# A change to a kernel

A Trainium2 kernel in Tile for eight cores. Each change is traced through the code before it is run; then its result is given, and at the end why.

## The inputs

From the reference program:

~~~python
D_MODEL = 1024
BATCH = 1
SEQ = 1024
DEPTH = 1
D_CONV = D_MODEL
CONV_WIDTH = 3
N_HEADS = 16
HEAD_DIM = 64
D_ATTN = N_HEADS * HEAD_DIM
ATTN_PATTERNS = ((128, 1), (512, 4), (2048, 16))
QB = 128
IN_COLS = 4 * D_CONV + 4 * D_ATTN + 2 * D_MODEL
EPS = 1e-6
kernel_name = "hybrid_gated_shortconv_dilated_alibi_attn"
_drawn_inputs = setup_float32
def setup_float32(seed: int = 0) -> dict:
    key = jax.random.key(0)
    ks = jax.random.split(key, 10)
    f32 = jnp.float32
    x = jax.random.normal(ks[0], (BATCH, SEQ, D_MODEL), f32)
    norm_g = 1.0 + 0.02 * jax.random.normal(ks[1], (DEPTH, D_MODEL), f32)
    w_in = jax.random.normal(ks[2], (DEPTH, D_MODEL, IN_COLS), f32) * D_MODEL ** -0.5
    b_merge = 0.01 * jax.random.normal(ks[3], (DEPTH, 2 * D_MODEL), f32)
    conv_w = jax.random.normal(ks[4], (DEPTH, CONV_WIDTH, D_CONV), f32) * CONV_WIDTH ** -0.5
    w_out_conv = jax.random.normal(ks[5], (DEPTH, D_CONV, D_MODEL), f32) * D_CONV ** -0.5
    w_out_attn = jax.random.normal(ks[6], (DEPTH, D_ATTN, D_MODEL), f32) * D_ATTN ** -0.5
    w_o = jax.random.normal(ks[7], (DEPTH, D_MODEL, D_MODEL), f32) * D_MODEL ** -0.5
    final_g = 1.0 + 0.02 * jax.random.normal(ks[8], (D_MODEL,), f32)
    return {"x": x, "norm_g": norm_g, "w_in": w_in, "b_merge": b_merge,
            "conv_w": conv_w, "w_out_conv": w_out_conv, "w_out_attn": w_out_attn,
            "w_o": w_o, "final_g": final_g}
def setup_float32(seed=0):
    import zlib
    import numpy as np
    out = dict(_drawn_inputs(seed))
    spreads = {}
    factors = {'norm_g': 3.994, 'b_merge': 29.547, 'final_g': 8.952}
    for name, (base, spread) in spreads.items():
        noise = np.random.default_rng([zlib.crc32(name.encode()), seed]).standard_normal(out[name].shape)
        drawn = base * np.exp(spread * noise) if base else spread * noise
        out[name] = __import__('jax').numpy.asarray(drawn.astype(out[name].dtype))
    for name, factor in factors.items():
        out[name] = (out[name] * factor).astype(out[name].dtype)
    return out
def setup_inputs():
    return {k: jnp.asarray(v).astype(jnp.bfloat16) for k, v in setup_float32(0).items()}
~~~

## The kernel

This version passes the check below.

~~~python
import numpy as np
import concourse.bass as bass
from concourse import mybir
from concourse.masks import make_identity
from concourse.libnrt import PhysicalAddress
from concourse.replica_groups import get_dma_mask_from_physical
AF = mybir.ActivationFunctionType
ALU = mybir.AluOpType
BF = mybir.dt.bfloat16
F32 = mybir.dt.float32
G8 = [list(range(8))]
EPS = 1e-6
NEG = -1.0e30
AGROUPS = (((0, 4), (4, 8)), ((0, 8),))
BGROUPS = (((1, 4), (4, 8)), ((0, 4), (4, 8)))
PIECES = ((0, 1), (1, 2), (2, 4), (4, 6), (6, 8))
ALL = ("core_a", "core_b", "hbm")
ORDER = (3, 2, 1, 0, 7, 6, 5, 4)
ARRIVE = {6: 13.8, 7: 15.3, 2: 18.4, 0: 19.8, 3: 21.5, 1: 22.9, 8: 24.5, 9: 25.9}
LAT = 0.13
DBG = 0
XA = 656
GSEM = ((18, 8), (19, 9))
TWO = ("mm", "lg0", "lg1", "p0", "p1", "pts0", "pts1", "th3")
class Op:
    pass
class Sched:
    def __init__(self, slots):
        self.ops, self.free = [], {r: [0.0] * n for r, n in slots.items()}
    def op(self, eng, dur, fn, deps=(), at=0.0, prio=0.0, acq=(), rel=()):
        o = Op()
        o.eng, o.dur, o.fn, o.at, o.prio, o.acq, o.rel = eng, dur, fn, at, prio, acq, list(rel)
        o.deps = [d for d in deps if d is not None]
        o.n, o.end = len(self.ops), None
        self.ops.append(o)
        return o
    def hold(self, slot, o):
        self.free[slot].pop()
        o.rel.append(slot)
    def emit(self, clock):
        todo = list(self.ops)
        while todo:
            best = None
            for eng, now in clock.items():
                ready = []
                for o in todo:
                    if o.eng != eng or any(d.end is None for d in o.deps) or any(not self.free[r] for r in o.acq):
                        continue
                    t = max([o.at] + [d.end + (LAT if d.eng != eng else 0.0) for d in o.deps])
                    t = max([t] + [min(self.free[r]) + LAT for r in o.acq])
                    ready.append((t, o))
                if not ready:
                    continue
                first = min(t for t, _ in ready)
                start = max(first, now if eng != "NET" else 0.0)
                _, _, t, o = min((o.prio, o.n, t, o) for t, o in ready if t <= start + 1e-9)
                start = max(t, start)
                if best is None or (start, o.n) < best[:2]:
                    best = (start, o.n, o)
            start, _, o = best
            for r in o.acq:
                self.free[r].remove(min(self.free[r]))
            o.end = start + o.dur
            if o.eng != "NET":
                clock[o.eng] = o.end
            for r in o.rel:
                self.free[r].append(o.end)
            todo.remove(o)
            if DBG: print("%8.3f %7.3f %s %s" % (start, o.dur, o.eng, o.prio))
            if o.fn is not None:
                o.fn()
        return clock
def input_shard_spec():
    return {"conv_w": (None, None, ALL), "x": (None, ALL, None)}
def _tables():
    q = np.arange(128)[:, None]
    j = np.arange(1024)[None, :]
    delta = q + 896 - j
    c = np.zeros(delta.shape, np.int64)
    for window, d in ((128, 1), (512, 4), (2048, 16)):
        c += (delta >= 0) & (delta % d == 0) & (delta <= window)
    logc = np.where(c > 0, np.log(np.maximum(c, 1).astype(np.float64)), NEG).astype(np.float32)
    slopes = np.exp2(-8.0 * np.arange(1, 17) / 16).astype(np.float32)
    sl = np.zeros((128, 16), np.float32)
    sl[:, :] = -slopes[None, :]
    pair = (np.arange(128)[:, None] % 32 == np.arange(128)[None, :] % 32).astype(np.float32)
    return logc, sl, pair
def kernel(tc, ins, outs):
    nc = tc.nc
    logc_np, sl_np, pair_np = _tables()
    logc_d = nc.inline_tensor(logc_np)
    sl_d = nc.inline_tensor(sl_np)
    pair_d = nc.inline_tensor(pair_np)
    x, w_in = ins["x"][0], ins["w_in"][0]
    out = outs[0][0]
    with (
        tc.sbuf_pool(name="const", bufs=1) as cp,
        tc.sbuf_pool(name="work", bufs=2) as wp,
        tc.psum_pool(name="pp", bufs=2) as pp,
        tc.psum_pool(name="ps", bufs=1) as ps,
    ):
        uh = [cp.tile([128, 8, b - a, 128], BF, name=f"uh{i}") for i, (a, b) in enumerate(PIECES)]
        rb = [cp.tile([128, 8, 64], BF, name=f"rb{i}") for i in range(2)]
        ra = [cp.tile([128, 8, 64], BF, name=f"ra{i}") for i in range(2)]
        rg = [[cp.tile([128, 8, 64], BF, name=f"rg{i}{t}") for t in range(2)] for i in range(2)]
        od = nc.dram_tensor("o_all", [2, 2, 8, 32, 1024], BF)[:, :, :, :, :]
        xd = nc.dram_tensor("x_all", [1024, 1024], BF)[:, :]
        with tc.collective(
            replica_groups=G8,
            shared_outs=[t[:] for t in (*uh, *rb, *ra, *rg[0], *rg[1])] + [xd, od],
            sems=22,
        ) as cc:
            with tc.manual_schedule():
                _body(tc, nc, cc, cp, wp, pp, ps, ins, x, w_in, out, pair_d, sl_d, logc_d, uh, rb, ra, rg, xd, od)
def _body(tc, nc, cc, cp, wp, pp, ps, ins, x, w_in, out, pair_d, sl_d, logc_d, uh, rb, ra, rg, xd, od):
    xo = cp.tile([128, 1024], BF, name="xo")
    nc.sync.dma_start(out=xo[:, 0:XA], in_=x[:, 0:XA])
    nc.scalar.dma_start(out=xo[:, XA:1024], in_=x[:, XA:1024])
    mhalf = cp.tile([128, 1], F32, name="mhalf")
    nc.vector.memset(mhalf[:], -0.5)
    epst = cp.tile([128, 1], F32, name="epst")
    nc.vector.memset(epst[:], EPS)
    tiny = cp.tile([128, 1], F32, name="tiny")
    nc.scalar.activation(tiny[:], mhalf[:], AF.Sqrt, scale=-1.0)
    grow = cp.tile([8, 128], BF, name="grow")
    nc.scalar.dma_start(out=grow[:], in_=ins["norm_g"][0].rearrange("(k p) -> k p", k=8))
    warm = cp.tile([128, 512], BF, name="warm")
    nc.gpsimd.memset(warm[:], 0.0)
    idn = cp.tile([128, 128], BF, name="idn")
    make_identity(nc, idn[:])
    pid = nc.sync.partition_id()
    wvz = cp.tile([128, 8, 256], BF, name="wvz")
    wst = {g: cp.tile([128, 8, 128], BF, name=f"w{g}")[:] for g in (0, 1, 2, 3, 4, 5, 8, 9)}
    wst[6] = wvz[:, :, 0:128]
    wst[7] = wvz[:, :, 128:256]
    def load_w(g):
        return nc.sync.dma_start(
            out=wst[g],
            in_=w_in[:, bass.ds(pid * 128 + g * 1024, 128)].rearrange("(k p) c -> p k c", p=128),
        )
    load_w(4)
    load_w(5)
    xr = cp.tile([128, 1024], BF, name="xr")
    nc.gpsimd.memset(xr[0:64, :], 0.0)
    xq = [cp.tile([128, 256], BF, name=f"xq{c}") for c in range(2)]
    pair = cp.tile([128, 128], F32, name="pair")
    wps = pp.tile([128, 512], F32, name="mm")
    def warm_up(n):
        for _ in range(n):
            nc.tensor.matmul(wps[:], warm[:, 0:128], warm[:], start=True, stop=True)
    ss = cp.tile([128, 2], F32, name="ss")
    rs = cp.tile([128, 1], F32, name="rs")
    junk = wp.tile([128, 1024], BF, name="junk", tag="p0")
    warm_up(4)
    nc.scalar.activation(junk[:, 0:XA], xo[:, 0:XA], AF.Square, scale=1.0 / 32, accum_out=ss[:, 0:1])
    nc.vector.tensor_tensor_reduce(
        junk[:, XA:1024], xo[:, XA:1024], xo[:, XA:1024], 1.0 / 1024, EPS, ALU.mult, ALU.add, ss[:, 1:2]
    )
    nc.scalar.activation(rs[:], ss[:, 0:1], AF.Sqrt, bias=ss[:, 1:2])
    nc.vector.reciprocal(rs[:], rs[:])
    gps = ps.tile([128, 8], BF, name="o")
    nc.tensor.transpose(gps[:], grow[:], idn[0:8, 0:8])
    gf = cp.tile([128, 8], F32, name="gf")
    nc.scalar.copy(gf[:], gps[:])
    warm_up(1)
    xs = cp.tile([128, 1024], BF, name="xs")
    tps, uss = [], []
    def norm(j):
        cs = slice(PIECES[j][0] * 128, PIECES[j][1] * 128)
        nc.vector.tensor_scalar(xs[:, cs], xo[:, cs], rs[:], None, ALU.mult)
    norm(0)
    norm(1)
    for j, (k0, k1) in enumerate(PIECES):
        tp = ps.tile([128, k1 - k0, 128], BF, name=("pt", "s0", "s1", "o", "pt")[j])
        us = cp.tile([128, k1 - k0, 128], BF, name=f"us{j}")
        for k in range(k0, k1):
            nc.tensor.transpose(tp[:, k - k0, :], xs[:, k * 128 : (k + 1) * 128], idn[:])
        warm_up(1 if j < 4 else 2)
        if j in (1, 2):
            norm(j + 2)
        for k in range(k0, k1):
            if j in (0, 2, 4):
                nc.vector.tensor_scalar(us[:, k - k0, :], tp[:, k - k0, :], gf[:, k : k + 1], None, ALU.mult)
            else:
                nc.scalar.activation(us[:, k - k0, :], tp[:, k - k0, :], AF.Copy, scale=gf[:, k : k + 1])
        if j == 0:
            norm(2)
        sem = cc.sems[j] if j < 4 else cc.sems[20]
        inc = cc.remote_dma_broadcast_einops(uh[j][:], us[:], remote_sem=sem, repeat="R p k s -> S p R k s")
        cc.wait_inc(sem, inc, acquire=[uh[j][:]])
        if j == 2:
            nc.gpsimd.memset(wvz[:, 0:1, 0:2], 0.0)
            load_w(6)
        if j == 4:
            nc.gpsimd.memset(wvz[:, 0:1, 128:130], 0.0)
            load_w(7)
    nsl = cp.tile([128, 2], F32, name="nsl")
    nc.sync.dma_start(out=nsl[:], in_=sl_d[:, bass.ds(pid * 2, 2)])
    logc = cp.tile([128, 1024], F32, name="logc")
    nc.sync.dma_start(out=logc[:], in_=logc_d[:, :])
    load_w(2)
    load_w(0)
    cw = cp.tile([128, 3], BF, name="cw")
    nc.sync.dma_start(out=cw[:], in_=ins["conv_w"][0].rearrange("t p -> p t"))
    load_w(3)
    load_w(1)
    bm = cp.tile([128, 2], BF, name="bm")
    for t in range(2):
        nc.sync.dma_start(
            out=bm[:, t : t + 1],
            in_=ins["b_merge"][0][bass.ds(pid * 128 + t * 1024, 128)].rearrange("(p o) -> p o", o=1),
        )
    load_w(8)
    load_w(9)
    wo = []
    for n in ("w_out_attn", "w_out_conv"):
        t = cp.tile([128, 8, 1024], BF, name=n)
        nc.sync.dma_start(out=t[:], in_=ins[n][0].rearrange("(k p) e -> p k e", p=128))
        wo.append(t)
    woa, woc = wo
    wof = cp.tile([128, 8, 1024], BF, name="w_o")
    fg = cp.tile([128, 256], BF, name="fg")
    for q in range(4):
        nc.sync.dma_start(
            out=fg[q * 32 : (q + 1) * 32, :],
            in_=ins["final_g"][q * 256 : (q + 1) * 256].unsqueeze(0).broadcast_to((32, 256)),
        )
    nc.sync.dma_start(out=pair[:], in_=pair_d[:, :])
    pid2 = nc.partition_id([mybir.EngineType.SP, mybir.EngineType.Activation])
    delta = wp.tile([128, 1024], F32, name="lg0")
    nc.gpsimd.iota(delta[:], [[-1, 1024]], base=896, channel_multiplier=1, allow_small_or_imprecise_dtypes=True)
    def ut(k, r0, r1):
        j = next(j for j, (a, b) in enumerate(PIECES) if a <= k < b)
        return uh[j][:, r0:r1, k - PIECES[j][0], :]
    sc = Sched({t: 2 if t in TWO else 1 for t in ("s0", "s1", "pt", "o", *TWO)})
    op = sc.op
    def psum(tag, shape, dt=F32):
        return (pp if tag == "mm" else ps).tile(shape, dt, name=tag)
    qT = cp.tile([128, 1024], BF, name="qT")
    kT = cp.tile([128, 1024], BF, name="kT")
    pq = ps.tile([128, 1024], F32, name="s0")
    pk = ps.tile([128, 1024], F32, name="s1")
    for k0, k1 in PIECES:
        for p, g in ((pq, 4), (pk, 5)):
            for hf in range(2):
                for k in range(k0, k1):
                    nc.tensor.matmul(
                        p[:, hf * 512 : (hf + 1) * 512],
                        wst[g][:, k, :],
                        ut(k, hf * 4, hf * 4 + 4),
                        start=k == 0,
                        stop=k == 7,
                    )
    def qk_evict(hf):
        hc = slice(hf * 512, (hf + 1) * 512)
        return (
            op("DVE", 0.6, lambda: nc.vector.tensor_copy(kT[:, hc], pk[:, hc]), at=15.2),
            op("ACT", 0.48, lambda: nc.scalar.activation(qT[:, hc], pq[:, hc], AF.Copy, scale=0.125), at=14.3),
        )
    ev0, ev1 = qk_evict(0), qk_evict(1)
    sc.hold("s0", ev1[1])
    sc.hold("s1", ev1[0])
    vb = cp.tile([128, 8, 128], BF, name="vb")
    sz = cp.tile([128, 8, 128], BF, name="sz")
    expset = op("ACT", 1.3, None, deps=[ev0[1], ev1[1]])
    def seq_unit(w, i0, at, prio):
        box = []
        def part(j):
            if j == 0:
                box.append(psum("mm", [128, 4, 128]))
            for k in range(8):
                nc.tensor.matmul(
                    box[0][:, j, :],
                    ut(k, i0 + j, i0 + j + 1).rearrange("p r s -> p (r s)"),
                    w[:, k, :],
                    start=k == 0,
                    stop=k == 7,
                )
        last = None
        for j in range(4):
            last = op("PE", 0.526, lambda j=j: part(j), deps=[last], at=at, prio=prio, acq=["mm"] if j == 0 else [])
        return last, box
    def unit(g, hf, prio):
        box = []
        def part(k0):
            if k0 == 0:
                box.append(psum("mm", [128, 512]))
            for k in range(k0, k0 + 2):
                nc.tensor.matmul(
                    box[0][:], wst[g][:, k, :], ut(k, hf * 4, hf * 4 + 4), start=k == 0, stop=k == 7
                )
        last = None
        for k0 in range(0, 8, 2):
            last = op(
                "PE", 0.526, lambda k0=k0: part(k0), deps=[last], at=ARRIVE[g], prio=prio, acq=["mm"] if k0 == 0 else []
            )
        return last, box
    v_done = {}
    sz_done = {}
    def v_unit(i0):
        pe, box = seq_unit(wst[6], i0, ARRIVE[6], 1)
        v_done[i0] = op("DVE", 0.6, lambda: nc.vector.tensor_copy(vb[:, i0 : i0 + 4, :], box[0][:]), deps=[pe], rel=["mm"], prio=1)
    def za_unit(i0, prio):
        pe, box = seq_unit(wst[7], i0, ARRIVE[7], prio)
        th = []
        def tanh():
            th.append(wp.tile([128, 4, 128], BF, name="th", tag="th3"))
            nc.scalar.activation(th[0][:], box[0][:], AF.Tanh, scale=0.5)
        t = op("ACT", 0.48, tanh, deps=[pe, expset], prio=prio, acq=["th3"])
        sz_done[i0] = op(
            "DVE",
            0.6,
            lambda: nc.vector.scalar_tensor_tensor(sz[:, i0 : i0 + 4, :], th[0][:], 1.0, box[0][:], ALU.add, ALU.mult),
            deps=[t],
            rel=["mm", "th3"],
            prio=prio,
        )
    v_unit(0)
    v_unit(4)
    za_unit(0, 3)
    za_unit(4, 30)
    bias = [None, None]
    def make_bias(h):
        bias[h] = cp.tile([128, 1024], F32, name=f"bias{h}")
        nc.vector.scalar_tensor_tensor(bias[h][:], delta[:], nsl[:, h : h + 1], logc[:], ALU.mult, ALU.add)
    b_done = [op("DVE", 1.2, lambda h=h: make_bias(h), at=16.9, prio=2) for h in range(2)]
    u = cp.tile([128, 1026], BF, name="u")
    nc.gpsimd.memset(u[:, 0:2], 0.0)
    cwf = cp.tile([128, 3], F32, name="cwf")
    cw_done = op("DVE", 0.07, lambda: nc.vector.tensor_copy(cwf[:], cw[:]), at=21.0, prio=29)
    bmh = cp.tile([128, 2], F32, name="bmh")
    bm_done = op("DVE", 0.07, lambda: nc.vector.tensor_scalar(bmh[:], bm[:], 0.5, None, ALU.mult), at=25.0, prio=29)
    recv = {}
    u_done = []
    def conv(hf, prio):
        b0 = hf * 512
        cgs, cv, th2, szc = [], [], [], []
        def e_cg():
            cgs.append(wp.tile([128, 512], BF, name="cgs"))
            nc.scalar.copy(cgs[0][:], bcg[0][:])
        def e_xc():
            nc.vector.tensor_tensor(u[:, 2 + b0 : 514 + b0], bxc[0][:], cgs[0][:], ALU.mult)
        def tap0():
            cv.append(wp.tile([128, 512], F32, name="cv"))
            nc.gpsimd.tensor_scalar(cv[0][:], u[:, b0 : b0 + 512], cwf[:, 0:1], None, ALU.mult)
        def tap(t):
            nc.vector.scalar_tensor_tensor(
                cv[0][:], u[:, b0 + t : b0 + t + 512], cwf[:, t : t + 1], cv[0][:], ALU.mult, ALU.add
            )
        def e_th():
            th2.append(wp.tile([128, 512], F32, name="th2"))
            nc.scalar.activation(th2[0][:], bzc[0][:], AF.Tanh, scale=0.5)
        def e_zc():
            szc.append(wp.tile([128, 512], F32, name="szc"))
            nc.vector.scalar_tensor_tensor(szc[0][:], th2[0][:], 1.0, bzc[0][:], ALU.add, ALU.mult)
        sa = cp.tile([128, 512], BF, name=f"sa{hf}")
        def e_bg():
            nc.vector.scalar_tensor_tensor(szc[0][:], szc[0][:], 0.5, bbg[0][:], ALU.mult, ALU.mult)
        def e_sa():
            nc.vector.tensor_tensor(sa[:], szc[0][:], cv[0][:], ALU.mult)
        def send():
            inc = cc.remote_dma_broadcast_einops(
                ra[hf][:], sa[:], remote_sem=cc.sems[6 + hf], rearrange="R p (S s) -> S p R s"
            )
            cc.wait_inc(cc.sems[6 + hf], inc, acquire=[ra[hf][:]])
        pcg, bcg = unit(2, hf, prio)
        o1 = op("ACT", 0.48, e_cg, deps=[pcg, expset], rel=["mm"], prio=prio)
        pxc, bxc = unit(0, hf, prio)
        o2 = op("DVE", 0.6, e_xc, deps=[pxc, o1, *u_done], rel=["mm"], prio=prio)
        u_done.append(o2)
        o3 = op("POOL", 1.6, tap0, deps=[o2, cw_done], prio=prio)
        o4 = op("DVE", 0.66, lambda: tap(1), deps=[o3], prio=prio + 1)
        o5 = op("DVE", 0.66, lambda: tap(2), deps=[o4], prio=prio + 1)
        pzc, bzc = unit(3, hf, prio)
        o6 = op("ACT", 0.48, e_th, deps=[pzc, expset], prio=prio)
        o7 = op("DVE", 0.6, e_zc, deps=[o6], rel=["mm"], prio=prio)
        pbg, bbg = unit(1, hf, prio)
        o8 = op("DVE", 0.6, e_bg, deps=[pbg, o7], rel=["mm"], prio=prio)
        o9 = op("DVE", 0.6, e_sa, deps=[o8, o5], prio=prio)
        o10 = op("POOL", 0.2, send, deps=[o9], prio=prio)
        recv["a", hf] = op("NET", 3.0, None, deps=[o10])
    tanhs = []
    def gates(hf, prios):
        done = []
        for t in (1, 0):
            prio = prios[t]
            sg = cp.tile([128, 512], BF, name=f"sg{hf}{t}")
            pe, box = unit(8 + t, hf, prio)
            th3 = []
            def tanh(t=t, th3=th3, box=box):
                th3.append(wp.tile([128, 512], BF, name="th3"))
                nc.scalar.activation(th3[0][:], box[0][:], AF.Tanh, bias=bmh[:, t : t + 1], scale=0.5)
            def fin(sg=sg, th3=th3):
                nc.vector.tensor_scalar(sg[:], th3[0][:], 0.5, 0.5, ALU.mult, ALU.add)
            def send(t=t, sg=sg):
                sem = cc.sems[GSEM[hf][t]]
                inc = cc.remote_dma_broadcast_einops(
                    rg[hf][t][:], sg[:], remote_sem=sem, rearrange="R p (S s) -> S p R s"
                )
                cc.wait_inc(sem, inc, acquire=[rg[hf][t][:]])
            o1 = op("ACT", 0.6, tanh, deps=[pe, expset, bm_done], rel=["mm"], acq=["th3"], prio=prio)
            tanhs.append(o1)
            o2 = op("DVE", 0.25, fin, deps=[o1], rel=["th3"], prio=prio)
            done.append(op("POOL", 0.2, send, deps=[o2], prio=prio))
            recv["g", hf, t] = op("NET", 3.0, None, deps=[done[-1]])
        return done
    ogT = cp.tile([128, 8, 128], BF, name="ogT")
    ogs = {0: [], 1: []}
    def attend(qb, prio):
        n = (qb + 1) * 128
        i0 = qb // 4 * 4
        s, p, pts = [None, None], [None, None], [None, None]
        st = {}
        def qk():
            for c0 in range(0, n, 512):
                for h in range(2):
                    hs = slice(h * 64, (h + 1) * 64)
                    if c0 == 0:
                        s[h] = psum(f"s{h}", [128, 1024])
                    c1 = min(c0 + 512, n)
                    nc.tensor.matmul(s[h][:, c0:c1], qT[hs, qb * 128 : n], kT[hs, c0:c1], start=True, stop=True)
        def mx(h):
            st["lg", h] = wp.tile([128, 1024], F32, name=f"lg{h}")
            st["m", h] = cp.tile([128, 1], F32, name=f"m{h}_{qb}")
            nc.vector.tensor_tensor_reduce(
                st["lg", h][:, :n],
                s[h][:, :n],
                bias[h][:, 896 - qb * 128 : 1024],
                -1.0,
                3.0e38,
                ALU.add,
                ALU.min,
                st["m", h][:],
            )
        def ex(h):
            p[h] = wp.tile([128, 1024], BF, name=f"p{h}")
            st["den", h] = cp.tile([128, 1], F32, name=f"den{h}_{qb}")
            nc.scalar.activation(
                p[h][:, :n], st["lg", h][:, :n], AF.Exp, bias=st["m", h][:], scale=-1.0, accum_out=st["den", h][:]
            )
        def rd(h):
            st["rden", h] = cp.tile([128, 1], F32, name=f"rden{h}_{qb}")
            nc.vector.reciprocal(st["rden", h][:], st["den", h][:])
        def tr(h):
            st["pt", h] = psum("pt", [128, 1024], BF)
            for kb in range(qb + 1):
                ks = slice(kb * 128, (kb + 1) * 128)
                nc.tensor.transpose(st["pt", h][:, ks], p[h][:, ks], idn[:])
        def cpy(h):
            pts[h] = wp.tile([128, 1024], BF, name=f"pts{h}")
            (nc.vector.tensor_copy, nc.scalar.copy)[h](pts[h][:, :n], st["pt", h][:, :n])
        def pv(h):
            if h == 0:
                st["o"] = psum("o", [128, 128])
            hs = slice(h * 64, (h + 1) * 64)
            for kb in range(qb + 1):
                ks = slice(kb * 128, (kb + 1) * 128)
                nc.tensor.matmul(st["o"][:, hs], pts[h][:, ks], vb[:, kb, hs], start=kb == 0, stop=kb == qb)
        def scale(h):
            if h == 0:
                st["og"] = cp.tile([128, 128], BF, name=f"og_{qb}")
            hs = slice(h * 64, (h + 1) * 64)
            nc.vector.scalar_tensor_tensor(
                st["og"][:, hs], st["o"][:, hs], st["rden", h][:], sz[:, qb, hs], ALU.mult, ALU.mult
            )
        def out_t():
            st["ot"] = psum("o", [128, 128], BF)
            nc.tensor.transpose(st["ot"][:], st["og"][:], idn[:])
        def out_c():
            nc.scalar.activation(ogT[:, qb, :], st["ot"][:], AF.Copy, scale=0.5)
        k = n / 1024
        o_qk = op("PE", 0.11 + 0.526 * k, qk, deps=[*ev0, *ev1], prio=prio, acq=["s0", "s1"])
        o_ex, o_rd, o_pv = [], [], []
        o_mx = [
            op("DVE", 0.07 + 1.07 * k, lambda h=h: mx(h), deps=[o_qk, b_done[h]], prio=prio, rel=[f"s{h}"], acq=[f"lg{h}"])
            for h in range(2)
        ]
        o_cp = []
        for h in range(2):
            o_ex.append(op("ACT", 0.28 + 0.85 * k, lambda h=h: ex(h), deps=[o_mx[h], expset], prio=prio, acq=[f"p{h}"], rel=[f"lg{h}"]))
            o_rd.append(op("DVE", 0.08, lambda h=h: rd(h), deps=[o_ex[h]], prio=prio))
            o_tr = op("PE", 0.526 * k, lambda h=h: tr(h), deps=[o_ex[h]], prio=prio, acq=["pt"], rel=[f"p{h}"])
            o_cp.append(
                op(
                    ("DVE", "ACT")[h],
                    (0.07 + 0.53 * k, 0.06 + 0.85 * k)[h],
                    lambda h=h: cpy(h),
                    deps=[o_tr],
                    prio=prio,
                    rel=["pt"],
                    acq=[f"pts{h}"],
                )
            )
        for h in range(2):
            o_pv.append(
                op(
                    "PE",
                    0.01 + 0.265 * k,
                    lambda h=h: pv(h),
                    deps=[o_cp[h], v_done[0], v_done[i0], *o_pv],
                    prio=prio,
                    acq=["o"] if h == 0 else [],
                    rel=[f"pts{h}"],
                )
            )
        o_sc = []
        for h in range(2):
            o_sc.append(
                op(
                    "DVE",
                    0.2,
                    lambda h=h: scale(h),
                    deps=[o_rd[h], o_pv[1], sz_done[i0], *o_sc],
                    prio=prio,
                    rel=["o"] if h == 1 else [],
                )
            )
        o_t = op("PE", 0.066, out_t, deps=o_sc, prio=prio - 0.5, acq=["o"])
        ogs[qb // 4].append(op("ACT", 0.16, out_c, deps=[o_t], prio=prio - 0.5, rel=["o"]))
    for i, qb in enumerate(ORDER):
        attend(qb, 4 + i)
    def send_attn(hf):
        inc = cc.remote_dma_broadcast_einops(
            rb[hf][:],
            ogT[:, hf * 4 : hf * 4 + 4, :].rearrange("p a b -> p (a b)"),
            remote_sem=cc.sems[4 + hf],
            rearrange="R p (S s) -> S p R s",
        )
        cc.wait_inc(cc.sems[4 + hf], inc, acquire=[rb[hf][:]])
    for hf in range(2):
        o1 = op("POOL", 0.2, lambda hf=hf: send_attn(hf), deps=ogs[hf], prio=0)
        recv["b", hf] = op("NET", 3.0, None, deps=[o1])
        if hf == 0:
            sent_a = o1
    def send_x():
        inc = cc.remote_dma_broadcast_einops(xd, xo[:], remote_sem=cc.sems[21], repeat="R p f -> S (R p) f")
        cc.wait_inc(cc.sems[21], inc, acquire=[xd])
        nc.sync.dma_start(out=xr[64:128, :], in_=xd[bass.ds(pid * 64 + 512, 64), :])
        for c in range(2):
            for q in range(4):
                nc.sync.dma_start(
                    out=xq[c][q * 32 : (q + 1) * 32, :],
                    in_=xd[bass.ds(pid * 64 + c * 32, 32), q * 256 : (q + 1) * 256],
                )
    def load_wo():
        nc.gpsimd.memset(wof[:, 0:1, 0:2], 0.0)
        nc.sync.dma_start(out=wof[:], in_=ins["w_o"][0].rearrange("(k p) e -> p k e", p=128))
    recv["x"] = op("NET", 9.0, None, deps=[op("POOL", 0.2, send_x, deps=[sent_a], prio=0)])
    conv(0, 40)
    g0 = gates(0, (45, 44))
    op("POOL", 0.2, load_wo, deps=g0, prio=45)
    conv(1, 50)
    gates(1, (51, 51))
    mgs, gas = {}, {}
    def y_piece(hf, r0, rn, w, src, t, c, tag, deps, at, prio, fine=None):
        box = []
        rows = slice(r0, r0 + rn)
        d = 0.526 * rn / 64
        def part(m0):
            if m0 == c or fine:
                box.append(psum(tag if m0 == c else fine, [128, 4, rn]))
            for m_ in range(m0, m0 + 2):
                for k in range(8):
                    nc.tensor.matmul(
                        box[-1][:, m_ - c, :],
                        w[:, k, m_ * 128 : (m_ + 1) * 128],
                        src[:, k, rows],
                        start=k == 0,
                        stop=k == 7,
                    )
        def gate(j0=0, j1=4):
            if j0 == 0:
                gas[hf, r0, c, t] = cp.tile([128, 4, rn], F32, name=f"g{t}{c}")
            js = slice(j0, j1)
            nc.vector.tensor_tensor(
                gas[hf, r0, c, t][:, js, :], box[j0 // 2 if fine else 0][:, js, :], rg[hf][t][:, c + j0 : c + j1, rows], ALU.mult
            )
        def merge(j0=0, j1=4):
            if j0 == 0:
                mgs[hf, r0, c] = cp.tile([128, 4, rn], BF, name=f"mg{c}")
            js = slice(j0, j1)
            nc.vector.tensor_tensor(
                mgs[hf, r0, c][:, js, :], gas[hf, r0, c, 1][:, js, :], gas[hf, r0, c, 0][:, js, :], ALU.add
            )
        o1 = op("PE", d, lambda: part(c), deps=deps, at=at, prio=prio, acq=[tag])
        o2 = op("PE", d, lambda: part(c + 2), deps=[o1], prio=prio, acq=[fine] if fine else [])
        if fine:
            return [
                op(
                    "DVE",
                    0.2,
                    lambda f=f, j=j: f(j, j + 2),
                    deps=[(o1, o2)[j // 2], recv["g", hf, t]],
                    prio=prio + i * 0.1,
                    rel=[] if i else [fine if j else tag],
                )
                for j in (0, 2)
                for i, f in enumerate((gate, merge))
            ][-1]
        e = 0.07 + 0.27 * rn / 64
        o3 = op("DVE", e, gate, deps=[o2, recv["g", hf, t]], prio=prio, rel=[tag])
        return op("DVE", e, merge, deps=[o3], prio=prio) if t == 0 else o3
    def y_rows(hf, r0, rn, tags, prios):
        a0 = y_piece(hf, r0, rn, woa, rb[hf], 1, 0, tags[0], [recv["b", hf]], 32.9, prios[0])
        a1 = y_piece(hf, r0, rn, woa, rb[hf], 1, 4, tags[1], [recv["b", hf], a0], 32.9, prios[0])
        c0 = y_piece(hf, r0, rn, woc, ra[hf], 0, 0, tags[2], [recv["a", hf], a0], 39.2, prios[1])
        c1 = y_piece(hf, r0, rn, woc, ra[hf], 0, 4, tags[3], [recv["a", hf], a1], 39.2, prios[1], "s0" if hf else None)
        return c0, c1
    def z_rows(hf, tz, tp, mdone, mg, prios, zero):
        yos, done, zs, sums, weighed = [], [], [], [], []
        fs = [cp.tile([128, 2], F32, name=f"fs{hf}")] if hf == 0 else [cp.tile([128, 1], F32, name=f"fs{hf}{c}") for c in range(2)]
        fr = [cp.tile(list(f.shape), F32, name=f"fr{hf}{c}") for c, f in enumerate(fs)]
        def finish(i, cs, deps):
            pf = []
            def pairs():
                pf.append(psum(tp[i], list(fs[i].shape)))
                nc.tensor.matmul(pf[0][:], pair[:], fs[i][:], start=True, stop=True)
            def last(c, j):
                nc.vector.tensor_scalar(yos[c][:], zgs[c][:], fr[i][:, j : j + 1], None, ALU.mult)
            p = 1 + i
            o5 = op("PE", 0.24, pairs, deps=deps, prio=p, acq=[tp[i]])
            o6 = op("ACT", 0.2, lambda: nc.scalar.activation(fr[i][:], pf[0][:], AF.Sqrt, bias=epst[:]), deps=[o5, sq_set], prio=p, rel=[tp[i]])
            o7 = op("DVE", 0.08, lambda: nc.vector.reciprocal(fr[i][:], fr[i][:]), deps=[o6], prio=p)
            for j, c in enumerate(cs):
                done.append(op("DVE", 0.3, lambda c=c, j=j: last(c, j), deps=[o7, weighed[c]], prio=p))
        zgs = [cp.tile([128, 256], F32, name=f"zg{hf}{c}") for c in range(2)]
        for c in range(2):
            yos.append(cp.tile([128, 256], BF, name=f"yo{hf}{c}"))
            box = []
            def first(c=c, box=box):
                box.append(psum(tz, [128, 256]))
                for q in range(4):
                    nc.tensor.matmul(
                        box[0][q * 32 : (q + 1) * 32, :],
                        idn[:, 64 + c * 32 : 96 + c * 32],
                        xr[:, q * 256 : (q + 1) * 256],
                        start=True,
                        stop=False,
                        tile_position=(0, q * 32),
                    )
            def part(k0, box=box, c=c):
                if hf == 0 and k0 == 0:
                    box.append(psum(tz, [128, 256]))
                for k in range(k0, k0 + 2):
                    for q in range(4):
                        nc.tensor.matmul(
                            box[0][q * 32 : (q + 1) * 32, :],
                            mg(c, k),
                            wof[:, k, q * 256 : (q + 1) * 256],
                            start=hf == 0 and k == 0,
                            stop=k == 7,
                            tile_position=(0, q * 32),
                        )
            def add_x(c=c, box=box):
                nc.vector.tensor_tensor(zgs[c][:], box[0][:], xq[c][:], ALU.add)
            def square(c=c, box=box):
                junk2 = wp.tile([128, 256], BF, name=f"junk2_{c}")
                acc = fs[0][:, c : c + 1] if hf == 0 else fs[c][:]
                nc.scalar.activation(junk2[:], (zgs[c] if hf == 0 else box[0])[:], AF.Square, scale=1.0 / 32, accum_out=acc)
            def weigh(c=c, box=box):
                nc.vector.tensor_tensor(zgs[c][:], (zgs[c] if hf == 0 else box[0])[:], fg[:], ALU.mult)
            p = 1 + c
            o2 = op("PE", 0.13, first, deps=[recv["x"], *zero], prio=prios[c] - 3, acq=[tz]) if hf else None
            for k0 in range(0, 8, 2):
                o2 = op(
                    "PE",
                    0.26,
                    lambda f=part, k0=k0: f(k0),
                    deps=[o2, mdone[c][k0 // 4], *zs],
                    at=57.0,
                    prio=prios[c],
                    acq=[tz] if hf == 0 and k0 == 0 else [],
                )
            zs = [o2]
            if hf == 0:
                o2 = op("DVE", 0.34, add_x, deps=[o2, recv["x"]], prio=p, rel=[tz])
            o3 = op("ACT", 0.36, square, deps=[o2], prio=p)
            sums.append(o3)
            weighed.append(op("DVE", 0.34, weigh, deps=[o2, o3], prio=p, rel=[tz] if hf else []))
            if hf:
                finish(c, [c], [o3])
        if hf == 0:
            finish(0, [0, 1], sums)
        return yos, done
    sq_set = op(
        "ACT", 1.3, lambda: nc.scalar.activation(tiny[:], mhalf[:], AF.Sqrt, scale=-1.0), deps=[*tanhs, *ogs[1]], prio=51
    )
    m0 = y_rows(0, 0, 64, ["mm"] * 4, (47, 47))
    yo0, y0_done = z_rows(
        0, "mm", ("o", "o"), (m0, m0), lambda c, k: mgs[0, 0, k // 4 * 4][:, k % 4, c * 32 : c * 32 + 32], (52, 52.1), m0
    )
    def chip_core(pa, rank):
        cores = (PhysicalAddress.from_phys(pa.phys - pa.phys % 8 + i, pa.node_id) for i in range(8))
        return next(c for c in cores if c.to_logical() % 8 == rank)
    def mask_of(src, dst):
        return 0xFFFF if src.phys == dst.phys else get_dma_mask_from_physical(src.phys, dst.phys)
    def to_first(hf, yos, groups, sem0):
        for arm in tc.SwitchCoreId([mybir.EngineType.Pool], n=128):
            me = arm.logical % 8
            dst = chip_core(arm.pa, 0)
            sem = sem0
            for c in range(2):
                if me < groups[c][0][0]:
                    sem += len(groups[c])
                    continue
                cc.remote_dma(
                    od[hf, c, me].rearrange("p (q f) -> q p f", q=4),
                    yos[c][:],
                    remote_sem=cc.sems[sem + next(i for i, (r0, r1) in enumerate(groups[c]) if r0 <= me < r1)],
                    pid=dst.pnc,
                    routing_id=dst.rid,
                    dma_engine_mask=mask_of(arm.pa, dst),
                )
                sem += len(groups[c])
            sem = sem0
            if me == 0:
                for c in range(2):
                    for r0, r1 in groups[c]:
                        n = sum(mask_of(chip_core(arm.pa, r), dst).bit_count() for r in range(r0, r1))
                        cc.wait_inc(cc.sems[sem], n, acquire=[od[hf, c, r0:r1]])
                        sem += 1
    def send_a():
        to_first(0, yo0, AGROUPS, 10)
    a_sent = op("POOL", 0.2, send_a, deps=y0_done, prio=52)
    m1 = y_rows(1, 0, 64, ["s0", "s1", "pt", "o"], (65, 65))
    yo1, y1_done = z_rows(
        1, "mm", ("s0", "s1"), (m1, m1), lambda c, k: mgs[1, 0, k // 4 * 4][:, k % 4, c * 32 : c * 32 + 32], (80, 80.1), y0_done
    )
    op("POOL", 0.0, None, deps=[*y1_done, a_sent, sq_set])
    sc.emit({"PE": 15.1, "DVE": 14.0, "ACT": 14.0, "POOL": 14.0, "NET": 0.0})
    to_first(1, yo1, BGROUPS, 13)
    rows = out.rearrange("(h r c p) e -> h c r p e", h=2, r=8, c=2)
    with tc.If(pid2 == 0):
        for hf, groups in ((0, AGROUPS), (1, BGROUPS)):
            for c in range(2):
                queue = nc.scalar if hf and c else nc.sync
                if groups[c][0][0]:
                    queue.dma_start(out=rows[hf, c, 0].rearrange("p (q f) -> q p f", q=4), in_=yo1[c][:])
                for r0, r1 in groups[c]:
                    queue.dma_start(out=rows[hf, c, r0:r1], in_=od[hf, c, r0:r1])
~~~

## The check

Each version is built for the chip and then run in the instruction-level simulator with its race detector on. The run must end, and the outputs must be finite and agree with the reference within bounds. A version can fail by a data race, a semaphore race, a deadlock, NaN or inf, wrong values, a read of memory that it has not written, or a refusal by the build. The simulator fills memory that was never written with NaN and refuses most reads of bytes that still belong to an earlier tile. Tile gives a tile its slot at its first write; tiles of one tag take their slots in the order in which the code first writes them, while other ready work may be reordered; a deadlock over slots is found when the kernel is built.

## Change 1, to the kernel above

~~~diff
--- before.py
+++ after.py
@@ -13,7 +13,7 @@
 NEG = -1.0e30
 AGROUPS = (((0, 4), (4, 8)), ((0, 8),))
 BGROUPS = (((1, 4), (4, 8)), ((0, 4), (4, 8)))
-PIECES = ((0, 1), (1, 2), (2, 4), (4, 6), (6, 8))
+PIECES = ((0, 1), (1, 2), (2, 3), (3, 4), (4, 6), (6, 8))
 ALL = ("core_a", "core_b", "hbm")
 ORDER = (3, 2, 1, 0, 7, 6, 5, 4)
 ARRIVE = {6: 13.8, 7: 15.3, 2: 18.4, 0: 19.8, 3: 21.5, 1: 22.9, 8: 24.5, 9: 25.9}
@@ -121,7 +121,7 @@
     epst = cp.tile([128, 1], F32, name="epst")
     nc.vector.memset(epst[:], EPS)
     tiny = cp.tile([128, 1], F32, name="tiny")
-    nc.scalar.activation(tiny[:], mhalf[:], AF.Sqrt, scale=-1.0)
+    nc.scalar.activation(tiny[:], mhalf[:], AF.Exp)
     grow = cp.tile([8, 128], BF, name="grow")
     nc.scalar.dma_start(out=grow[:], in_=ins["norm_g"][0].rearrange("(k p) -> k p", k=8))
     warm = cp.tile([128, 512], BF, name="warm")
@@ -133,13 +133,13 @@
     wst = {g: cp.tile([128, 8, 128], BF, name=f"w{g}")[:] for g in (0, 1, 2, 3, 4, 5, 8, 9)}
     wst[6] = wvz[:, :, 0:128]
     wst[7] = wvz[:, :, 128:256]
-    def load_w(g):
+    def load_w(g, k0=0, k1=8):
         return nc.sync.dma_start(
-            out=wst[g],
-            in_=w_in[:, bass.ds(pid * 128 + g * 1024, 128)].rearrange("(k p) c -> p k c", p=128),
+            out=wst[g][:, k0:k1, :],
+            in_=w_in[k0 * 128 : k1 * 128, bass.ds(pid * 128 + g * 1024, 128)].rearrange("(k p) c -> p k c", p=128),
         )
     load_w(4)
-    load_w(5)
+    load_w(5, 0, 4)
     xr = cp.tile([128, 1024], BF, name="xr")
     nc.gpsimd.memset(xr[0:64, :], 0.0)
     xq = [cp.tile([128, 256], BF, name=f"xq{c}") for c in range(2)]
@@ -156,8 +156,7 @@
     nc.vector.tensor_tensor_reduce(
         junk[:, XA:1024], xo[:, XA:1024], xo[:, XA:1024], 1.0 / 1024, EPS, ALU.mult, ALU.add, ss[:, 1:2]
     )
-    nc.scalar.activation(rs[:], ss[:, 0:1], AF.Sqrt, bias=ss[:, 1:2])
-    nc.vector.reciprocal(rs[:], rs[:])
+    nc.gpsimd.tensor_scalar(rs[:], ss[:, 0:1], ss[:, 1:2], -0.5, ALU.add, ALU.pow)
     gps = ps.tile([128, 8], BF, name="o")
     nc.tensor.transpose(gps[:], grow[:], idn[0:8, 0:8])
     gf = cp.tile([128, 8], F32, name="gf")
@@ -171,12 +170,12 @@
     norm(0)
     norm(1)
     for j, (k0, k1) in enumerate(PIECES):
-        tp = ps.tile([128, k1 - k0, 128], BF, name=("pt", "s0", "s1", "o", "pt")[j])
+        tp = ps.tile([128, k1 - k0, 128], BF, name=("pt", "s0", "s1", "o", "pt", "o")[j])
         us = cp.tile([128, k1 - k0, 128], BF, name=f"us{j}")
         for k in range(k0, k1):
             nc.tensor.transpose(tp[:, k - k0, :], xs[:, k * 128 : (k + 1) * 128], idn[:])
-        warm_up(1 if j < 4 else 2)
-        if j in (1, 2):
+        warm_up(1 if j < 5 else 2)
+        if j in (1, 2, 3):
             norm(j + 2)
         for k in range(k0, k1):
             if j in (0, 2, 4):
@@ -185,13 +184,16 @@
                 nc.scalar.activation(us[:, k - k0, :], tp[:, k - k0, :], AF.Copy, scale=gf[:, k : k + 1])
         if j == 0:
             norm(2)
-        sem = cc.sems[j] if j < 4 else cc.sems[20]
+        sem = cc.sems[j] if j < 4 else cc.sems[(20, 17)[j - 4]]
         inc = cc.remote_dma_broadcast_einops(uh[j][:], us[:], remote_sem=sem, repeat="R p k s -> S p R k s")
         cc.wait_inc(sem, inc, acquire=[uh[j][:]])
-        if j == 2:
+        if j == 0:
+            nc.gpsimd.memset(wst[5][:, 4:5, 0:2], 0.0)
+            load_w(5, 4, 8)
+        if j == 4:
             nc.gpsimd.memset(wvz[:, 0:1, 0:2], 0.0)
             load_w(6)
-        if j == 4:
+        if j == 5:
             nc.gpsimd.memset(wvz[:, 0:1, 128:130], 0.0)
             load_w(7)
     nsl = cp.tile([128, 2], F32, name="nsl")
@@ -262,7 +264,7 @@
     sc.hold("s1", ev1[0])
     vb = cp.tile([128, 8, 128], BF, name="vb")
     sz = cp.tile([128, 8, 128], BF, name="sz")
-    expset = op("ACT", 1.3, None, deps=[ev0[1], ev1[1]])
+    expset = op("ACT", 0.0, None, deps=[ev0[1], ev1[1]])
     def seq_unit(w, i0, at, prio):
         box = []
         def part(j):
~~~

### Trace

1. The diff by hunk.
 - `PIECES`: the third piece splits into (2,3) and (3,4), so there are six pieces; `uh`, `us`, `ut` and the q/k loop follow.
 - `tiny`: Sqrt with scale -1 becomes Exp of -0.5.
 - `load_w`: gains `k0, k1`; group 5 loads only k 0..3 at first.
 - `rs`: ACT Sqrt plus DVE reciprocal becomes one Pool `tensor_scalar` with add and pow.
 - Piece loop: the tag tuple gains a sixth entry, "o"; `warm_up` and `norm` conditions shift by one.
 - Semaphores: piece 4 uses 20 and piece 5 uses 17. Group 5's second half loads after j == 0; groups 6 and 7 move to j == 4 and j == 5.
 - `expset`: model duration 1.3 becomes 0.0.

2. Piece coverage. The widths are 1,1,1,1,2,2, which sum to 8. `uh` tiles have shape [128,8,w,128], and `shared_outs` takes `*uh`, so the sixth is shared as well. `ut(3)` finds j=3 and index 0; `ut(5)` finds j=4 and index 1; `ut(7)` finds j=5 and index 1. Total bytes of `uh` and `us` are as before, so SBUF does not grow.

3. Is semaphore 17 free? Pieces use 0..3, 20, 17. `send_attn` uses 4 and 5, conv 6 and 7, GSEM 18, 8, 19, 9, `send_x` 21. `to_first(0)` starts at 10: c=0 has two groups (10, 11), c=1 has one (12). `to_first(1)` starts at 13 with two and two groups, 13..16. Thus 17 has one user and lies below `sems=22`. No increment meets another wait.

4. Are all columns of `xs` written before the transposes? Before the loop: norm(0), norm(1). Trip j=0 ends with norm(2). Trips 1, 2, 3 emit norm(3), norm(4), norm(5). Trip 3 transposes columns 384..511, written by norm(3) in trip 1; trip 5 transposes 768..1023, written by norm(5) in trip 3. Every read follows its writer.

5. PSUM slots of the loop. Banks: mm 2, s0 2, s1 2, pt 1, o 1, which is eight. `tp` holds at most 2*128*2 = 512 bytes. "o" goes gps, then tp3, then tp5. gps is read by `nc.scalar.copy(gf[:], gps[:])` ahead of the loop; tp3 is read by ACT in trip 3 into `us3`, emitted before tp5's first transpose. "pt" holds tp0, then tp4, with tp0 read in trip 0. After the loop `pq` takes s0 (last tp1) and `pk` takes s1 (last tp2). The bank's previous reader always stands earlier in the code, so slot waits point backwards only.

6. Evacuation: j=0,2,4 on DVE, 1,3,5 on ACT, each covering k0..k1 with `gf[:, k:k+1]`. Each `us{j}` is fully written before its broadcast.

7. Group 5 weights. `load_w(5, 0, 4)` writes `wst[5][:,0:4,:]`, [128,4,128], from w_in rows 0..511, whose rearrangement gives k=4. `load_w(5, 4, 8)` takes rows 512..1023 into k 4..7. Does the memset destroy data? It writes k=4, columns 0..1, before the second load in the code, and the load overwrites them; Tile orders that write-after-write. The q/k matmuls come after both loads. Full calls such as `load_w(6)` resolve to `[:, 0:8, :]`, unchanged in shape.

8. Can the SP queue stall for ever on that memset? The SP load waits for Pool, whose memset stands behind the trip-0 broadcast. That needs us0, hence x, `rs`, `gf` and `idn`; x's DMAs were issued first, and `grow` is on the ACT queue. None of these needs a later SP instruction. Each core also sends piece 0 before any later receipt is consumed, so a cross-core cycle has no start. Groups 6 and 7 follow the same pattern, and their first reader is the later `v_unit`/`za_unit`.

9. The new Pool instruction: `nc.gpsimd.tensor_scalar(rs[:], ss[:, 0:1], ss[:, 1:2], -0.5, ALU.add, ALU.pow)`. All operands are fp32 in SBUF, so the rule that GpSimd cannot access PSUM is respected. Column 0 holds the ACT sum of (x/32)^2 over 656 columns, column 1 the DVE sum over 368 columns starting from EPS. Together they give mean(x^2)+EPS, and power -0.5 is the removed reciprocal square root. The base is about 1 and positive, so no NaN. `tap0` already uses a pointer scalar on this engine; the Trainium skill does not say whether pow is accepted there, which leaves a small residue. Tile supplies the semaphores from ACT and DVE to Pool and on to DVE's `norm(0)`.

10. `tiny` with Exp: reads `mhalf`, already written, and yields 0.607, which nothing consumes. The Trainium skill's ScalarE page lists table loads as placed by the back end before each activation that needs one, so values do not depend on warming. Later Sqrt users sit behind `sq_set`, which still runs Sqrt on `mhalf`.

11. `expset` has no function; its change only moves the order in which `emit` writes code. Can the new order break something that lacks a dependency?
 - `delta` occupies a real lg0 slot until both `make_bias` ops. Those have prio 2 and are both ready at 16.9, ahead of prio 4 and above, so the second lg0 reuse cannot precede them.
 - `load_wo` is no dependency of z's reads of `wof`. Yet z waits for m0, which needs `recv["g",0,*]`, 3.0 after the g0 sends, and for 57.0; Pool ops last at most 1.6, so the load is written first.
 - mm: could y of half 0 take both slots before gates(0)? The gates units (44, 45) become ready at 25.9 and 24.5, y at 32.9 with prio 47, so gates take a free slot first.

12. Tags `g{t}{c}` and `mg{c}` have one slot and serve both halves. Could half 1's merge be written before z of half 0 reads mg? Half 1's merge needs all attention, conv(1) and gates(1) on PE: about 11 + 33.6 from 15.1, then its own 2.1, near 62 at the earliest, plus the gate flight. z of half 0 is eligible from 57 at prio 52, against 65, and needs 2.1 of PE. ACT time saved does not lower this PE total, so half 0 stays ahead.

13. Matmul grouping: each of pq, pk × hf is one 512-column bank, with `start=k == 0` in the first piece only and `stop=k == 7` in the last. Interleaving of the six pieces keeps each bank with a single open group.

14. Weighing: no certain fault appears. The riskiest new access is the late half of `wst[5]`, closed by `load_w(5, 4, 8)` standing before the q/k matmuls; the reordered emission and pow on Pool are the remaining doubts. The version is expected to pass.

Verdict before the run: it passes the check (chance of passing: 86 in 100).

### Result

The version was refused by the build.

~~~text
AssertionError: tensor_scalar on nc.gpsimd: op0=add and op1=pow must each be one of bypass, add, subtract, mult, max, min, is_equal, is_gt, is_ge, is_le, is_lt, the Pool engine's TENSOR_SCALAR op set (neuron-cc: NCC_IXCG966 "Instruction engine check failed (Pool)"; a bit-vector op pair is a Vector-engine-only form there, NCC_IBIR766). not_equal and the bit-vector ops run on nc.vector.tensor_scalar; divide, pow, mod and abs_max on neither engine's tensor_scalar
~~~

## Trying a fix

The build refuses `nc.gpsimd.tensor_scalar(rs[:], ss[:, 0:1], ss[:, 1:2], -0.5, ALU.add, ALU.pow)`, which the change put in place of a Sqrt activation and a reciprocal. In the message op0=add is in the Pool set and op1=pow is not, and pow is refused on either engine's `tensor_scalar`, so moving the line to `nc.vector` would fail too. No other printed line uses pow. Step 9 left exactly this open. A repair must give (ss0 + ss1) to the power -0.5 with accepted instructions. Restoring Sqrt would do, but it brings back the function that the change removed ahead of Exp. The base is positive, so Exp of -0.5 times Ln of the sum gives the same value. The Trainium skill's page "ScalarE: Activation LUTs" lists a set holding both Ln and Exp.

~~~diff
--- before.py
+++ after.py
@@ -157,5 +157,6 @@
         junk[:, XA:1024], xo[:, XA:1024], xo[:, XA:1024], 1.0 / 1024, EPS, ALU.mult, ALU.add, ss[:, 1:2]
     )
-    nc.gpsimd.tensor_scalar(rs[:], ss[:, 0:1], ss[:, 1:2], -0.5, ALU.add, ALU.pow)
+    nc.scalar.activation(rs[:], ss[:, 0:1], AF.Ln, bias=ss[:, 1:2])
+    nc.scalar.activation(rs[:], rs[:], AF.Exp, scale=-0.5)
     gps = ps.tile([128, 8], BF, name="o")
     nc.tensor.transpose(gps[:], grow[:], idn[0:8, 0:8])
~~~

Both new instructions are ScalarE activations, so the Pool operation check no longer applies. The bias operand has the form of the removed Sqrt line, and the second instruction reads and writes one fp32 column, ordered by Tile before `norm(0)`. Ln near 1 is small, and its error is halved before Exp. Residual risks are support for Ln and a fault in the sixth piece or in the emission order that the refusal hid. Chance of passing: 87 in 100.

The patched version passed the check.

The run confirms that the build and the check accept the Ln and Exp pair, and that no fault behind the refusal fails the check; the patched version was not run on a chip. The patch cures the fault. It gives up the move of this arithmetic to Pool. Restoring the Sqrt and reciprocal lines was another possible repair, untested inside this change. Which table set the back end picks is not shown.

## Why change 1 failed

The deciding rule comes from the build's message: each op of a `tensor_scalar` must be one that the engine accepts for that instruction form. Shapes, dtypes and memory play no part, since `rs` and both columns of `ss` are fp32 in SBUF. Before the change these lines were safe because the inverse root was made by `AF.Sqrt` on ScalarE and `nc.vector.reciprocal`, with no ALU op outside the set.

On a chip. The build refuses this version, so no program exists and nothing reaches a chip.

The trace in hindsight. Step 9 went wrong. It quoted the right line and checked memory, dtype, the sign of the base and the value, then left the acceptance of the op as "a small residue". The support it offered, that `tap0` already uses a pointer scalar on this engine, shows only `ALU.mult` with `None` as second scalar. In the printed kernel no `tensor_scalar` on either engine uses anything but mult or add. A pairing of op, instruction form and engine with no precedent deserved the main weight, not a place in step 14 among the "remaining doubts" after the `wst[5]` load. Step 14's "no certain fault appears" and its forecast of a pass were false for the same reason: the refusal of pow is certain.

Step 12's PE totals rest on the `Sched` model's durations, which choose the order of emission. The sums agree with those durations (about 11 for attention, sixteen units of 2.1 for the 33.6) and decide nothing here. Steps 2, 3 and 7, on coverage, semaphores and the weight load, agree with the code, and the patched version, which passed, leaves those lines as they are.

To carry over. When a change moves arithmetic to another engine or fuses it into one instruction, check each ALU op against the set that the engine allows for that instruction form. Correct operands and correct mathematics do not make the op acceptable, and a precedent with another op does not either.
